# Two-layer decoder pass with four mixing branches and a gated feed-forward network

A Trainium2 kernel in Tile, and a series of changes to it. Each change is traced through the code, then its result is given.

The kernel keeps the transposed activations in `perm` as F32R high and low parts, `xh` and `xl`, and `layer` runs over them twice. `wload` stages each weight block it is given in `wst`, `act.copy` writes its high part `wh` and `dve.tensor_sub` its remainder `wl`, and `mm3` forms a product from three matmuls into PSUM. `mtile` and `mtiles` produce projections in two column chunks, in tiles of PSUM tag `g`; the PSUM tags `g` and `a` have four one-bank slots each. Attention, convolution, pooling and top-k work uses SBUF tiles in tagged pools, and `rows_gemm` adds the output and feed-forward products into the rows `x`. Data dependencies between tiles, and the slot count of each tag, order the whole program.

## The inputs

The reference program's inputs, by name, type and shape:

~~~text
x_prompt: float32 [1, 512, 1024]
x_sample: float32 [8, 16, 1024]
cache_a_ckv: float32 [2, 8, 512, 128]
cache_a_krope: float32 [2, 8, 512, 32]
cache_b_k: float32 [2, 8, 512, 4, 64]
cache_b_v: float32 [2, 8, 512, 4, 64]
cache_b_kidx: float32 [2, 8, 512, 32]
state_pool: float32 [2, 8, 15, 256]
state_conv: float32 [2, 8, 30, 256]
state_ffn: float32 [2, 8, 2, 5632]
rel_bias: float32 [32, 4]
ln_in_g: float32 [1024]
ln_in_b: float32 [1024]
w_in: float32 [2, 1024, 6148]
a_q_norm: float32 [2, 192]
a_kv_norm: float32 [2, 128]
a_w_qup: float32 [2, 192, 384]
a_w_kvup: float32 [2, 128, 512]
pool_w: float32 [2, 4, 64, 64]
pool_scale: float32 [2, 256]
conv_w: float32 [2, 31, 256]
conv_b: float32 [2, 256]
conv_ln_g: float32 [2, 256]
conv_ln_b: float32 [2, 256]
w_branch: float32 [2, 4, 256, 1024]
w_out: float32 [2, 1024, 1024]
ln1_g: float32 [2, 1024]
ln1_b: float32 [2, 1024]
w_up: float32 [2, 1024, 5632]
ffn_conv_w: float32 [2, 3, 5632]
ffn_conv_b: float32 [2, 5632]
w_down: float32 [2, 2816, 1024]
ln2_g: float32 [2, 1024]
ln2_b: float32 [2, 1024]
~~~

## The kernel

This version passes the check below. Parts that the changes do not touch are left out, as marked.

~~~python
import math
import numpy as np
import concourse.bass as bass
import concourse.tile as tile
from concourse import mybir
F32 = mybir.dt.float32
F32R = mybir.dt.float32r
AF = mybir.ActivationFunctionType
ALU = mybir.AluOpType
AX = mybir.AxisListType
PSUM = bass.MemoryType.PSUM
DRAM = bass.MemoryType.DRAM
L = 2
D = 1024
TP = 512
NS = 8
TS = 16
T = 640
NT = 5
NJ = 22
DFF = 2816
ALPHA = (2 * L) ** 0.25
EPS = 1e-5
A_SCALE = 96 ** -0.5
B_SCALE = 0.125
IDX_SCALE = (4 ** -0.5) * (32 ** -0.5)
NEG = -1.0e30
GONE = -3.0e38
CUT = -2.0e38
CH = ((0, 384), (384, 640))
G2W = 356
PC_PS, PC_CB, PC_LG, PC_LB, PC_CW, PC_FW, PC_FB = 0, 2, 4, 6, 8, 70, 202
NPC = 246
def body(tc, I, O):
    nc = tc.nc
    pe, act, dve, pool, sp = nc.tensor, nc.scalar, nc.vector, nc.gpsimd, nc.sync
    stack = []
    def open_pool(name, **kw):
        cm = tc.tile_pool(name=name, **kw)
        p = cm.__enter__()
        stack.append(cm)
        return p, cm
    def close_pool(cm):
        cm.__exit__(None, None, None)
    perm, perm_cm = open_pool("perm", bufs=1)
    psg, psg_cm = open_pool("psg", bufs=1, space=PSUM)
    dram, dram_cm = open_pool("dram", bufs=1, space=DRAM)
    uid = [0]
    def mk(p, tag, cols, bufs=1, dt=F32, parts=128):
        uid[0] += 1
        return p.tile([parts, cols], dt, name=f"{tag}_{uid[0]}", tag=tag, bufs=bufs)
    def gps():
        return mk(psg, "g", 512, 4)
    def aps():
        return mk(psg, "a", 512, 4)
    xh = [perm.tile([128, 8, b - a], F32R, name=f"xh{i}") for i, (a, b) in enumerate(CH)]
    xl = [perm.tile([128, 8, b - a], F32R, name=f"xl{i}") for i, (a, b) in enumerate(CH)]
    ident = perm.tile([128, 128], F32, name="ident")
    rep4 = perm.tile([128, 4, 128], F32, name="rep4")
    rep2 = perm.tile([128, 2, 128], F32, name="rep2")
    bm4 = perm.tile([128, 128], F32, name="bm4")
    bm2 = perm.tile([128, 128], F32, name="bm2")
    topm = perm.tile([128, 128], F32, name="topm")
    vis0 = perm.tile([128, 128], F32, name="vis0")
    cosT = perm.tile([128, NT, 16], F32, name="cosT")
    sinT = perm.tile([128, NT, 16], F32, name="sinT")
    half = perm.tile([128, 16], F32, name="half")
    invw = perm.tile([128, 34], F32, name="invw")
    biasP = dram.tile([4, 128, 512], F32, name="biasP")
    biasS = dram.tile([4, 128, 640], F32, name="biasS")
    vtab = dram.tile([4, 384], F32, name="vtab")
    xd = [[dram.tile([128, D], F32, name=f"xd{i}_{t}") for t in range(NT)] for i in range(L)]
    bkd = [[dram.tile([128, T], F32, name=f"bkd{i}_{k}") for k in range(2)] for i in range(L)]
    bqd = [[dram.tile([128, T], F32, name=f"bqd{i}_{k}") for k in range(2)] for i in range(L)]
    bvd = [[dram.tile([128, 256], F32, name=f"bvd{i}_{t}") for t in range(NT)] for i in range(L)]
    for dst, src in (
        (ident, I["ident"]), (rep4, I["rep4"]), (rep2, I["rep2"]), (bm4, I["bm4"]), (bm2, I["bm2"]),
        (topm, I["topm"]), (cosT, I["cos_t"]), (sinT, I["sin_t"]),
        (invw, I["invw"]),
    ):
        sp.dma_start(dst, src)
    dve.memset(vis0, 0.0)
    dve.memset(vis0[0:64, 64:128], NEG)
    pool.memset(half, -0.5)
    flip = [0]
    def cp(dst, src):
        flip[0] ^= 1
        if flip[0]:
            act.copy(dst, src)
        else:
            dve.tensor_copy(dst, src)
    def rsqrt(p, var, n, scale=None):
        r = mk(p, "rs", 4, 4)
        dve.tensor_scalar(r[:, :n], var, 1.0 if scale is None else scale, EPS, op0=ALU.mult, op1=ALU.add)
        pool.tensor_tensor(r[:, :n], r[:, :n], half[:, :n], op=ALU.pow)
        return r
    def wload(src, cols=1024, p=None, nb=3):
        with tc.high_priority(offset=4000):
            st = mk(perm, "wst", 1024, 3)
            sp.dma_start(st[:, :cols], src)
            wh = mk(p or perm, "wh", 1024, nb, F32R)
            act.copy(wh[:, :cols], st[:, :cols])
            wl = mk(p or perm, "wl", 1024, nb, F32R)
            dve.tensor_sub(wl[:, :cols], st[:, :cols], wh[:, :cols].bitcast(F32))
        return wh, wl
    def mm3(ps, ah, al, bh, bl, first, last):
        pe.matmul(ps, lhsT=ah, rhs=bh, start=first, stop=False)
        pe.matmul(ps, lhsT=ah, rhs=bl, start=False, stop=False)
        pe.matmul(ps, lhsT=al, rhs=bh, start=False, stop=last)
    def mtile(src):
        wh, wl = wload(src)
        out = []
        for c, (a, b) in enumerate(CH):
            ps = gps()[:, : b - a]
            for k in range(8):
                mm3(ps, wh[:, k * 128 : k * 128 + 128], wl[:, k * 128 : k * 128 + 128],
                    xh[c][:, k, :], xl[c][:, k, :], k == 0, k == 7)
            out.append(ps)
        return out
    def mtiles(srcs):
        ws = [wload(s) for s in srcs]
        out = [[] for _ in srcs]
        for c, (a, b) in enumerate(CH):
            for i, (wh, wl) in enumerate(ws):
                ps = gps()[:, : b - a]
                for k in range(8):
                    mm3(ps, wh[:, k * 128 : k * 128 + 128], wl[:, k * 128 : k * 128 + 128],
                        xh[c][:, k, :], xl[c][:, k, :], k == 0, k == 7)
                out[i].append(ps)
        return out
    def xcol(t):
        return (0, t * 128) if t < 3 else (1, (t - 3) * 128)
    def ln_rows(p, z, t, gb, dests):
        st = mk(p, "bst", 12, 2)
        for h in range(2):
            dve.bn_stats(st[:, h * 6 : h * 6 + 6], z[:, h * 512 : h * 512 + 512])
        mv = mk(p, "bmv", 2, 2)
        dve.bn_aggr(mv, st.rearrange("p (c s) -> p c s", c=2))
        r = rsqrt(p, mv[:, 1:2], 1)
        dve.scalar_tensor_tensor(z, z, mv[:, 0:1], gb[:, 0, :], op0=ALU.subtract, op1=ALU.mult)
        dve.scalar_tensor_tensor(z, z, r[:, 0:1], gb[:, 1, :], op0=ALU.mult, op1=ALU.add)
        for d in dests:
            sp.dma_start(d, z)
    def x_transpose(z, t):
        c, o = xcol(t)
        for h in range(2):
            ps = aps()
            for k in range(4):
                pe.transpose(ps[:, k * 128 : k * 128 + 128], z[:, (h * 4 + k) * 128 : (h * 4 + k) * 128 + 128], ident)
            pv = ps.rearrange("p (k n) -> p k n", k=4)
            hi = xh[c][:, h * 4 : h * 4 + 4, o : o + 128]
            act.copy(hi, pv)
            dve.tensor_sub(xl[c][:, h * 4 : h * 4 + 4, o : o + 128], pv, hi.bitcast(F32))
    pre, pre_cm = open_pool("pre", bufs=1)
    oh = pre.tile([32, 384], F32, name="oh")
    sp.dma_start(oh, I["onehot"])
    rb = pre.tile([32, 4], F32, name="rb")
    sp.dma_start(rb, I["rel_bias"])
    rev = pre.tile([128, 128], F32, name="rev")
    sp.dma_start(rev, I["rev"])
    rev16 = pre.tile([128, 128], F32, name="rev16")
    sp.dma_start(rev16, I["rev16"])
    own = pre.tile([128, 128], F32, name="own")
    sp.dma_start(own, I["own"])
    gbi = pre.tile([128, 2, D], F32, name="gbi")
# ... lines 166 to 173 left out
    vs = pre.tile([4, 384], F32, name="vs")
# ... lines 175 to 200 left out
                          nw.unsqueeze(1).to_broadcast([128, NS, 16]), op=ALU.add)
        sp.dma_start(biasS[h], bs)
    close_pool(pre_cm)
    for l in range(L):
        layer(tc, l, I, O, locals())
    close_pool(dram_cm)
    close_pool(psg_cm)
    close_pool(perm_cm)
def layer(tc, l, I, O, E):
    nc = tc.nc
    pe, act, dve, pool, sp = nc.tensor, nc.scalar, nc.vector, nc.gpsimd, nc.sync
    mk, gps, aps, cp, rsqrt, wload, mm3, mtile, mtiles = (
        E[k] for k in ("mk", "gps", "aps", "cp", "rsqrt", "wload", "mm3", "mtile", "mtiles"))
    xh, xl, ident = E["xh"], E["xl"], E["ident"]
    rep4, rep2, bm4, bm2 = E["rep4"], E["rep2"], E["bm4"], E["bm2"]
    xcol, ln_rows, x_transpose = E["xcol"], E["ln_rows"], E["x_transpose"]
    biasP, biasS, xd, bkd, bqd, bvd = (E[k] for k in ("biasP", "biasS", "xd", "bkd", "bqd", "bvd"))
    topm, vis0, cosT, sinT, invw = (E[k] for k in ("topm", "vis0", "cosT", "sinT", "invw"))
    def op(nm, side="left"):
        cm = tc.tile_pool(name=f"{nm}{l}", bufs=1, side=side, reuse_waits="tile")
        return cm.__enter__(), lambda: cm.__exit__(None, None, None)
    prm, close_prm = op("prm")
    pc = mk(prm, "pc", NPC)
    sp.dma_start(pc, I["pc"][l])
    accp, close_accp = op("acc")
    acc = [mk(accp, f"acc{m}", T) for m in range(8)]
    bh, bl = [None] * 4, [None] * 4
    def branch_tiles(p, ns):
        for n in ns:
            bh[n] = [mk(p, f"bh{n}{k}", T, 1, F32R) for k in range(2)]
            bl[n] = [mk(p, f"bl{n}{k}", T, 1, F32R) for k in range(2)]
    brc, close_brc = op("brc")
    branch_tiles(brc, (2, 3, 0))
    at, close_at = op("at")
    gp, close_gp = op("gp")
    mq, close_mq = op("mq")
    cv, close_cv = op("cv")
    def cache():
        return mk(at, "ca", 512, 4)
    def evac(dst, pair, scale=None):
        for ps, (a, b) in zip(pair, CH):
            if scale is not None:
                act.mul(dst[:, a:b], ps, scale)
            else:
                cp(dst[:, a:b], ps)
    def split_out(n, k, cols, src, scale=None, rows=slice(0, 128)):
        hi = bh[n][k][rows, cols]
        if scale is None:
            act.copy(hi, src)
            dve.tensor_sub(bl[n][k][rows, cols], src, hi.bitcast(F32))
        else:
            act.activation(hi, src, AF.Copy, scale=scale)
            dve.scalar_tensor_tensor(bl[n][k][rows, cols], src, scale, hi.bitcast(F32), op0=ALU.mult, op1=ALU.subtract)
    def s3(ap):
        return ap.rearrange("p (s q) -> p s q", s=NS)
    ac = []
    uc = mtiles([I["wa"][l, 8 + i] for i in range(3)]) + [mtile(I["wa"][l, 11])]
    for k in range(2):
        ep_ = mk(cv, "cep", 542, 2)
        es_ = mk(cv, "ces", NS * 46, 2)
        esv = s3(es_)
        pool.memset(ep_[:, 0:30], 0.0)
        sp.dma_start(esv[:, :, 0:30], I["st_conv"][l, k])
        pa, pg = uc[2 * k], uc[2 * k + 1]
        act.mul(ep_[:, 30:414], pa[0], 0.5)
        act.mul(ep_[:, 414:542], pa[1][:, 0:128], 0.5)
        act.mul(esv[:, :, 30:46], s3(pa[1][:, 128:256]), 0.5)
        th = mk(cv, "cacc", T, 2)
        for ps, (a, b) in zip(pg, CH):
            act.activation(th[:, a:b], ps, AF.Tanh, scale=0.5)
        dve.scalar_tensor_tensor(ep_[:, 30:542], th[:, 0:TP], 1.0, ep_[:, 30:542], op0=ALU.add, op1=ALU.mult)
        dve.scalar_tensor_tensor(esv[:, :, 30:46], s3(th[:, TP:T]), 1.0, esv[:, :, 30:46], op0=ALU.add, op1=ALU.mult)
        sp.dma_start(O["p_conv"][l, k], ep_[:, 512:542])
        sp.dma_start(O["s_conv"][l, k], esv[:, :, 16:46])
        a_ = th
        as_ = s3(a_[:, TP:T])
        for j in range(31):
            w = pc[:, PC_CW + k * 31 + j : PC_CW + k * 31 + j + 1]
            if j == 0:
                bcol = pc[:, PC_CB + k : PC_CB + k + 1]
                dve.tensor_scalar(a_[:, 0:TP], ep_[:, 0:TP], w, bcol, op0=ALU.mult, op1=ALU.add)
                dve.tensor_scalar(as_, esv[:, :, 0:16], w, bcol, op0=ALU.mult, op1=ALU.add)
            else:
                dve.scalar_tensor_tensor(a_[:, 0:TP], ep_[:, j : j + TP], w, a_[:, 0:TP], op0=ALU.mult, op1=ALU.add)
                dve.scalar_tensor_tensor(as_, esv[:, :, j : j + 16], w, as_, op0=ALU.mult, op1=ALU.add)
        ac.append(a_)
    ix, close_ix = op("ix")
    gq = mk(ix, "gq", 320)
    sp.dma_start(gq, I["gq"][l].partition_broadcast(128))
    ckvt = mk(mq, "ckvt", 128)
    wtok = mk(at, "wtok", NT * 4)
    ckvT = mk(mq, "ckvT", T)
    krT = mk(mq, "krT", T)
    cq0 = mk(ix, "cq0", T)
    cq1 = mk(ix, "cq1", T)
    g2 = [aps() if t < 4 else gps() for t in range(NT)]
    for kp in range(4):
        wh, wl = wload(I["w2"][l, kp], 2 * G2W)
        for kk in range(2):
            k = kp * 2 + kk
            for t in range(NT):
                c, o = xcol(t)
                ps = g2[t][:, :G2W]
                mm3(ps, xh[c][:, k, o : o + 128], xl[c][:, k, o : o + 128],
                    wh[:, kk * G2W : kk * G2W + G2W], wl[:, kk * G2W : kk * G2W + G2W], k == 0, k == 7)
    for t in range(NT):
        tm = mk(ix, "tm", G2W, 2)
        act.copy(tm, g2[t][:, :G2W])
        ss = mk(ix, "ss", 2, 2)
        junk = mk(ix, "jk", 192, 1)
        act.activation(junk, tm[:, 0:192], AF.Square, accum_out=ss[:, 0:1])
        act.activation(junk[:, 0:128], tm[:, 192:320], AF.Square, accum_out=ss[:, 1:2])
        dve.tensor_scalar(ss[:, 0:1], ss[:, 0:1], 128.0 / 192.0, None, op0=ALU.mult)
        r = rsqrt(ix, ss, 2, 1.0 / 128.0)
        cqn = mk(ix, "cqn", 192, 2)
        dve.scalar_tensor_tensor(cqn, tm[:, 0:192], r[:, 0:1], gq[:, 0:192], op0=ALU.mult, op1=ALU.mult)
        ck = mk(ix, "ck", 128, 2) if t < 4 else ckvt
        dve.scalar_tensor_tensor(ck, tm[:, 192:320], r[:, 1:2], gq[:, 192:320], op0=ALU.mult, op1=ALU.mult)
        pool.tensor_scalar(wtok[:, t * 4 : t * 4 + 4], tm[:, 352:356], IDX_SCALE, None, op0=ALU.mult)
        kr = mk(ix, "kr", 128, 2)
        rt = mk(ix, "rt", 64, 2)
        x1, x2 = tm[:, 320:336], tm[:, 336:352]
        pool.tensor_tensor(rt[:, 0:16], x1, cosT[:, t, :], op=ALU.mult)
        pool.tensor_tensor(rt[:, 16:32], x2, sinT[:, t, :], op=ALU.mult)
        pool.tensor_tensor(rt[:, 32:48], x1, sinT[:, t, :], op=ALU.mult)
        pool.tensor_tensor(rt[:, 48:64], x2, cosT[:, t, :], op=ALU.mult)
        pool.tensor_tensor(kr[:, 0:16], rt[:, 0:16], rt[:, 16:32], op=ALU.subtract)
        pool.tensor_tensor(kr[:, 16:32], rt[:, 32:48], rt[:, 48:64], op=ALU.add)
        pool.tensor_copy(kr[:, 32:128].rearrange("p (r d) -> p r d", r=3),
                         kr[:, 0:32].unsqueeze(1).to_broadcast([128, 3, 32]))
        if t < 4:
            sp.dma_start(O["p_krope"][l, t * 128 : t * 128 + 128], kr[:, 0:32])
            sp.dma_start(O["p_ckv"][l, t * 128 : t * 128 + 128], ck)
        else:
            sp.dma_start(O["s_krope"][l], kr[:, 0:32])
            sp.dma_start(O["s_ckv"][l], ck)
# ... lines 337 to 350 left out
    def qup(m):
        out = []
        for a, b in CH:
            ps = gps()[:, : b - a]
            pe.matmul(ps, lhsT=wq[:, m * 128 : m * 128 + 128], rhs=cq0[:, a:b], start=True, stop=False)
            pe.matmul(ps, lhsT=wq1[0:64, m * 128 : m * 128 + 128], rhs=cq1[0:64, a:b], start=False, stop=True)
            out.append(ps)
        return out
# ... lines 359 to 373 left out
    qidx = mk(ix, "qidx", T)
    evac(qidx, mtile(I["wa"][l, 0]))
    kidx = mk(ix, "kidx", T)
    evac(kidx, mtile(I["wa"][l, 1]))
    sp.dma_start(O["p_kidx"][l], kidx[0:32, 0:TP])
    sp.dma_start(O["s_kidx"][l], kidx[0:32, TP:T])
    wk = [mk(at, f"wk{i}", w) for i, w in enumerate((256, 384, 512, T))]
    for qt in range(1, 4):
        W = 128 * (qt + 1)
        w_ = wk[qt - 1]
        for h in range(4):
# ... lines 385 to 391 left out
            if h == 0:
                dve.tensor_scalar(w_, rl, w, None, op0=ALU.mult)
            else:
                dve.scalar_tensor_tensor(w_, rl, w, w_, op0=ALU.mult, op1=ALU.add)
        dve.memset(w_[0:64, W - 64 : W], NEG)
# ... lines 397 to 408 left out
    for h in range(4):
# ... lines 410 to 420 left out
        if h == 0:
            dve.tensor_scalar(w_, rl, w, None, op0=ALU.mult)
        else:
            dve.scalar_tensor_tensor(w_, rl, w, w_, op0=ALU.mult, op1=ALU.add)
    dve.tensor_tensor(w_[:, 512:T], w_[:, 512:T], topm, op=ALU.add)
    close_ix()
    pm, close_pm = op("pm")
    for k in range(2):
        pu = mtile(I["wa"][l, 6 + k])
        ext = mk(pm, "pt", 775, 4)
        sev = ext[:, 527:775].rearrange("p (s j) -> p s j", s=NS)
        pool.memset(ext[:, 0:15], 0.0)
        sp.dma_start(sev[:, :, 0:15], I["st_pool"][l, k])
        act.copy(ext[:, 15:399], pu[0])
        act.copy(ext[:, 399:527], pu[1][:, 0:128])
        act.copy(sev[:, :, 15:31], s3(pu[1][:, 128:256]))
        sp.dma_start(O["p_pool"][l, k], ext[:, 512:527])
        sp.dma_start(O["s_pool"][l, k], sev[:, :, 16:31])
        levels = []
        prev, off = ext, 1
        for i in range(2 if k == 0 else 4):
            sm = mk(pm, "pt", 775, 4)
            lo = 2 * off - 1
# ... lines 444 to 464 left out
    for t in range(NT):
        tcl = slice(t * 128, t * 128 + 128)
        ps = aps()[:, 0:256]
        pe.transpose(ps[:, 0:128], ac[0][:, tcl], ident)
        pe.transpose(ps[:, 128:256], ac[1][:, tcl], ident)
        st = mk(cl, "cst", 6, 2)
        dve.bn_stats(st, ps)
# ... lines 472 to 477 left out
        for k in range(2):
            pe.transpose(pv[:, k * 128 : k * 128 + 128], n_[:, k * 128 : k * 128 + 128], ident)
            act.activation(ac[k][:, tcl], pv[:, k * 128 : k * 128 + 128], AF.Identity,
                           scale=pc[:, PC_LG + k : PC_LG + k + 1], bias=pc[:, PC_LB + k : PC_LB + k + 1])
    for k in range(2):
        th = mk(cl, "th", T, 1)
        act.activation(th, ac[k], AF.Tanh, scale=0.5)
        dve.scalar_tensor_tensor(th, th, 1.0, ac[k], op0=ALU.add, op1=ALU.mult)
        split_out(3, k, slice(0, T), th, 0.5)
    close_cl()
    close_cv()
    m2, close_m2 = op("m2")
    for k in range(2):
        b_ = mk(m2, "P", T, 3)
        evac(b_, mtile(I["wa"][l, 2 + k]))
        sp.dma_start(O["p_bk"][l, k], b_[:, 0:TP])
        sp.dma_start(O["s_bk"][l, k], b_[:, TP:T])
        sp.dma_start(bkd[l][k], b_)
    for k in range(2):
        b_ = mk(m2, "P", T, 3)
        evac(b_, mtile(I["wa"][l, 4 + k]), B_SCALE)
        sp.dma_start(bqd[l][k], b_)
    g1 = [aps() if t < 4 else gps() for t in range(NT)]
    for kp in range(2):
        wh, wl = wload(I["w1"][l, kp])
        for kk in range(4):
            k = kp * 4 + kk
            for t in range(NT):
                c, o = xcol(t)
                mm3(g1[t][:, :256], xh[c][:, k, o : o + 128], xl[c][:, k, o : o + 128],
                    wh[:, kk * 256 : kk * 256 + 256], wl[:, kk * 256 : kk * 256 + 256], k == 0, k == 7)
    for t in range(NT):
        b_ = mk(m2, "P", T, 3)[:, 0:256]
        cp(b_, g1[t][:, :256])
        dst = O["p_bv"][l, t * 128 : t * 128 + 128] if t < 4 else O["s_bv"][l]
        sp.dma_start(dst, b_)
        sp.dma_start(bvd[l][t], b_)
    prow = mk(m2, "prow", 192)
    sp.dma_start(prow, I["prow"])
    srow = mk(m2, "srow", 640)[0:8]
    sp.dma_start(srow, I["srow"])
    wkv = mk(m2, "wkv", 512)
    sp.dma_start(wkv, I["wkvup"][l])
# ... lines 521 to 532 left out
    def col():
        return mk(at, "col", 1, 12)
    def soft(P, W, src_ops):
        sm = col()
        src_ops(sm)
        rc = col()
        dve.reciprocal(rc, sm)
        dve.tensor_scalar(P[:, :W], P[:, :W], rc, None, op0=ALU.mult)
    def transposed(P, n, PT):
        for b0 in range(0, n, 4):
            nb = min(4, n - b0)
            ps = aps()
            for b in range(nb):
                pe.transpose(ps[:, b * 128 : b * 128 + 128], P[:, (b0 + b) * 128 : (b0 + b) * 128 + 128], ident)
            cp(PT[:, b0 * 128 : (b0 + nb) * 128], ps[:, : nb * 128])
        return PT
    def negmax(srcs):
        ms = col()
        if len(srcs) == 1:
            dve.tensor_reduce(ms, srcs[0], axis=AX.X, op=ALU.max, negate=True)
        else:
            m2_ = mk(at, "col2", 2, 4)
            for i, s_ in enumerate(srcs):
                dve.tensor_reduce(m2_[:, i : i + 1], s_, axis=AX.X, op=ALU.max, negate=True)
            dve.tensor_reduce(ms, m2_, axis=AX.X, op=ALU.min)
        mb = col()
        dve.tensor_scalar(mb, ms, A_SCALE, None, op0=ALU.mult)
        return mb
    def pt(nm, p):
        return mk(p, nm, T, 3)
    for qt in range(4):
        W = 128 * (qt + 1)
        qs = slice(qt * 128, qt * 128 + 128)
        po = aps()
        for h in range(4):
# ... lines 568 to 572 left out
            pe.matmul(ps, lhsT=qn[k][ns, qs], rhs=kn[k][ns, 0:W], start=False, stop=False)
            pe.matmul(ps[:, W - 64 : W], lhsT=prow[32 * h : 32 * h + 1, 0:128], rhs=prow[32 * h : 32 * h + 1, 128:192],
                      start=False, stop=True, tile_position=(32 * h, 0))
            mb = negmax([ps])
            P = pt("P", m2)
            soft(P, W, lambda sm: act.activation(P[:, :W], ps, AF.Exp, scale=A_SCALE, bias=mb, accum_out=sm))
            PT = transposed(P, qt + 1, mk(m2, "PT", T, 2))
# ... lines 580 to 601 left out
    for p in range(4):
# ... lines 603 to 617 left out
        pe.matmul(pn, lhsT=qb[:, rows], rhs=krT[:, TP:T], start=False, stop=False)
        pe.matmul(pn, lhsT=srow[:, rows], rhs=srow[:, 512:640], start=False, stop=True)
        mb = negmax([ps, pn])
        P = pt("P", m2)
# ... lines 622 to 625 left out
        PT = transposed(P, 5, mk(m2, "PT", T, 2))
# ... lines 627 to 645 left out
    def gate(m, n, p):
        pg = mtile(I["wg"][l, n, m])
        g_ = mk(p, "gt", T, 2)
        for ps, (a, b) in zip(pg, CH):
            act.activation(g_[:, a:b], ps, AF.Tanh, scale=0.5)
        return g_
    def branch(m, n, p, g_, dst):
        with tc.high_priority(offset=4000):
# ... lines 654 to 656 left out
            act.copy(wh, st)
            wl = mk(p, "wbl", 256, 2, F32R)
            dve.tensor_sub(wl, st, wh.bitcast(F32))
        for a, b in CH:
            ps = gps()[:, : b - a]
            for k in range(2):
                o = k * 128
                mm3(ps, wh[:, o : o + 128], wl[:, o : o + 128], bh[n][k][:, a:b], bl[n][k][:, a:b], k == 0, k == 1)
            dve.scalar_tensor_tensor(dst[:, a:b], g_[:, a:b], 1.0, ps, op0=ALU.add, op1=ALU.mult)
    def phase(n):
        for m in range(8):
            g_ = gate(m, n, gp)
            if n == 2:
                branch(m, n, gp, g_, acc[m])
            else:
                branch(m, n, gp, g_, g_)
                pool.tensor_tensor(acc[m], acc[m], g_, op=ALU.add)
# ... lines 674 to 678 left out
    for i in range(4):
        for r_ in range(17 if i == 3 else 16):
            m8 = mk(at, "m8", 8, 4)
            dve.max(out=m8, in_=wk[i])
            dve.match_replace(out=wk[i], in_to_replace=m8, in_values=wk[i], imm_value=GONE)
        dve.tensor_scalar(wk[i], wk[i], CUT, NEG, op0=ALU.is_gt, op1=ALU.mult)
    def dsa_soft(parts, comb, P):
        W = sum(w for _, w in parts)
# ... lines 687 to 692 left out
        if len(parts) == 1:
            mb = m2_[:, 0:1]
        else:
            mb = col()
            dve.tensor_reduce(mb, m2_, axis=AX.X, op=ALU.min)
# ... lines 698 to 709 left out
    for k in range(2):
        po = aps()
        for hf in range(2):
# ... lines 713 to 716 left out
            for qt in range(4):
                W = 128 * (qt + 1)
                qs = slice(qt * 128, qt * 128 + 128)
                cb = mk(ds, "cb", T, 2)
                pool.tensor_tensor(cb[:, :W], bi[:, 512 - W : 512], wk[qt - 1] if qt else vis0, op=ALU.add)
                ps = aps()[:, :W]
                pe.matmul(ps, lhsT=bq[k][ns, qs], rhs=bk[k][ns, 0:W], start=True, stop=True)
                P = pt("P", ds)
                dsa_soft([(ps, W)], cb, P)
                PT = transposed(P, qt + 1, pt("PT", ds))
# ... lines 727 to 736 left out
    for k in range(2):
        PTs = []
        for hf in range(2):
# ... lines 740 to 751 left out
            P = pt("P", ds)
# ... lines 753 to 785 left out
        ml.append(l_)
    close_r2()
    close_brc()
    close_accp()
    dx, close_dx = op("dx")
    x = [mk(dx, f"x{t}", D) for t in range(NT)]
    for t in range(NT):
        sp.dma_start(x[t], xd[l][t])
    ep, close_ep = op("ep")
    def rows_gemm(parts, hh, hl, src, after):
        for pi, kps in enumerate(parts):
            lastp = pi == len(parts) - 1
            ks = [k for kp in kps for k in (2 * kp, 2 * kp + 1)]
            def add(ps, t, hf):
                zs = x[t][:, hf * 512 : hf * 512 + 512]
                if pi == 0:
                    dve.scalar_tensor_tensor(zs, zs, ALPHA, ps, op0=ALU.mult, op1=ALU.add)
                else:
                    dve.tensor_tensor(zs, zs, ps, op=ALU.add)
            def unit(ps, t, k, w):
                ts_ = slice(t * 128, t * 128 + 128)
                o = (k % 2) * 512
                mm3(ps, hh[k][:, ts_], hl[k][:, ts_], w[0][:, o : o + 512], w[1][:, o : o + 512], k == ks[0], k == ks[-1])
            if not lastp:
                for hf in range(2):
                    pst = [aps() if t < 4 else gps() for t in range(NT)]
                    for kp in kps:
                        w = wload(src(kp, hf))
                        for k in (2 * kp, 2 * kp + 1):
                            for t in range(NT):
                                unit(pst[t], t, k, w)
                                if k == ks[-1]:
                                    add(pst[t], t, hf)
            else:
                ws = [[wload(src(kp, hf), p=ep, nb=4) for kp in kps] for hf in range(2)]
                for t in range(NT):
                    for hf in range(2):
                        ps = aps()
                        for k in ks:
                            unit(ps, t, k, ws[hf][(k - ks[0]) // 2])
                        add(ps, t, hf)
                    after(t)
            yield pi
    gb = mk(dx, "gb", 2 * D).rearrange("p (i d) -> p i d", i=2)
    sp.dma_start(gb, I["ln1"][l].partition_broadcast(128))
    def after1(t):
        ln_rows(dx, x[t], t, gb, [])
        x_transpose(x[t], t)
    for _ in rows_gemm([[0, 1], [2, 3]], mh, ml, lambda kp, hf: I["wo"][l, hf, kp], after1):
        pass
    sf = mk(ep, "sf", 44 * 16)
    sp.dma_start(sf, I["st_ffn"][l])
    sfv = sf.rearrange("p (j s i) -> p j s i", j=44, s=NS)
    nf = mk(ep, "nf", 44 * 18)
    nfv = nf.rearrange("p (j i) -> p j i", j=44)
    hh, hl = {}, {}
    first = mtiles([I["wu"][l, jj] for jj in (0, NJ, 1)])
    def up(j):
        accs = []
        for i_, jj in enumerate((j, NJ + j)):
            pu = first[2 * j + i_] if 2 * j + i_ < 3 else mtile(I["wu"][l, jj])
            ext = mk(ep, "ext", 658, 2)
            sev = ext[:, 514:658].rearrange("p (s i) -> p s i", s=NS)
            pool.memset(ext[:, 0:2], 0.0)
            pool.tensor_copy(sev[:, :, 0:2], sfv[:, jj])
            act.copy(ext[:, 2:386], pu[0])
            act.copy(ext[:, 386:514], pu[1][:, 0:128])
            act.copy(sev[:, :, 2:18], s3(pu[1][:, 128:256]))
            pool.tensor_copy(nfv[:, jj, 0:2], ext[:, 512:514])
            pool.tensor_copy(s3(nfv[:, jj, 2:18]), sev[:, :, 16:18])
            ac = mk(ep, "uac", 656, 2)
            wc = [pc[:, PC_FW + jj * 3 + i : PC_FW + jj * 3 + i + 1] for i in range(3)]
            act.activation(ac, ext[:, 2:658], AF.Identity, scale=wc[2], bias=pc[:, PC_FB + jj : PC_FB + jj + 1])
            for i in (1, 0):
                dve.scalar_tensor_tensor(ac, ext[:, i : i + 656], wc[i], ac, op0=ALU.mult, op1=ALU.add)
            accs.append(ac)
        va_, ga_ = accs
        th = mk(ep, "eth", 656, 1)
        act.activation(th, ga_, AF.Tanh, scale=0.5)
        dve.scalar_tensor_tensor(ga_, th, 1.0, ga_, op0=ALU.add, op1=ALU.mult)
        hv = th[:, 0:T]
        dve.scalar_tensor_tensor(hv[:, 0:TP], ga_[:, 0:TP], 0.5, va_[:, 0:TP], op0=ALU.mult, op1=ALU.mult)
        g3 = ga_[:, 512:656].rearrange("p (s i) -> p s i", s=NS)
        v3 = va_[:, 512:656].rearrange("p (s i) -> p s i", s=NS)
        dve.scalar_tensor_tensor(s3(hv[:, TP:T]), g3[:, :, 2:18], 0.5, v3[:, :, 2:18], op0=ALU.mult, op1=ALU.mult)
        h_ = mk(df, "hh", T, 9, F32R)
        l_ = mk(df, "hl", T, 9, F32R)
        act.copy(h_, hv)
        dve.tensor_sub(l_, hv, h_.bitcast(F32))
        hh[j], hl[j] = h_, l_
    gb2 = mk(dx, "gb", 2 * D).rearrange("p (i d) -> p i d", i=2)
    sp.dma_start(gb2, I["ln2"][l].partition_broadcast(128))
    def after2(t):
        last = l == L - 1
        dst = O["y"][t * 128 : t * 128 + 128, :] if last else xd[l + 1][t]
        ln_rows(dx, x[t], t, gb2, [dst])
        if not last:
            x_transpose(x[t], t)
    parts = [[0, 1, 2], [3, 4, 5], [6, 7, 8], [9, 10]]
    run = rows_gemm(parts, hh, hl, lambda kp, hf: I["wd"][l, hf, kp], after2)
    for kps in parts:
        for kp in kps:
            up(2 * kp)
            up(2 * kp + 1)
        next(run)
    for _ in run:
        pass
    sp.dma_start(O["ffn"][l], nf)
    close_ep()
    close_dx()
    close_df()
    close_prm()
def _bucket(rel):
    f = np.float32
    n = np.abs(rel)
    nf = np.maximum(n, 1).astype(f)
    large = 8 + (np.log(nf / f(8)) / f(math.log(16)) * f(8)).astype(np.int32)
    large = np.minimum(large, 15)
    return np.where(rel > 0, 16, 0) + np.where(n < 8, n, large)
def _constants():
    f = np.float32
    C = {}
    C["ident"] = np.eye(128, dtype=f)
    r = np.arange(128)
    C["rep4"] = np.stack([((r[:, None] // 32 == h) & (r[:, None] % 32 == r[None, :] % 32)) for h in range(4)], 1).astype(f)
    C["rep2"] = np.stack([((r[:, None] // 64 == h) & (r[:, None] % 64 == r[None, :] % 64)) for h in range(2)], 1).astype(f)
    s = r // 16
# ... lines 913 to 917 left out
    for i in range(128):
        free = np.flatnonzero(~same[i])[:4]
        top[i, free] = [3.0e38, 2.9e38, 2.8e38, 2.7e38]
    C["topm"] = top
    prow = np.zeros((128, 192), f)
    prow[:, 0:64] = 1.0
    prow[:, 128:192] = NEG
    C["prow"] = prow
    srow = np.zeros((8, 640), f)
    for i in range(8):
        srow[i, i * 64 : i * 64 + 64] = 1.0
        srow[i, 512:640] = np.where(s == i, 0.0, NEG)
    C["srow"] = srow
    freqs = f(10000.0) ** (-np.arange(16, dtype=f) / f(16))
    pos = np.concatenate([np.arange(TP), np.tile(TP + np.arange(TS), NS)]).astype(f)
    ang = pos[:, None] * freqs[None, :]
    cos, sin = np.cos(ang).astype(f), np.sin(ang).astype(f)
    C["cos_t"] = np.ascontiguousarray(cos.reshape(NT, 128, 16).transpose(1, 0, 2))
    C["sin_t"] = np.ascontiguousarray(sin.reshape(NT, 128, 16).transpose(1, 0, 2))
    C["cos_c"] = np.ascontiguousarray(np.tile(np.concatenate([cos, cos], 1), (1, 4)).T)
    C["sin_c"] = np.ascontiguousarray(np.tile(np.concatenate([-sin, sin], 1), (1, 4)).T)
# ... lines 939 to 951 left out
def _lay(inp):
    A = {k: np.asarray(v) for k, v in inp.items()}
    f = np.float32
    R = dict(_constants())
# ... lines 956 to 959 left out
    def mt(w_, cols):
        s_ = w_[:, :, cols]
        return s_.reshape(L, 8, 128, 128).transpose(0, 2, 1, 3).reshape(L, 128, 1024)
    def rng(o, n=128):
        return np.arange(o, o + n)
    tiles = [rng(off["qi"]), np.tile(rng(off["ki"], 32), 4)]
# ... lines 966 to 968 left out
    for k in range(2):
        tiles += [rng(off["ca"] + 128 * k), rng(off["cg"] + 128 * k)]
    R["wa"] = c(np.stack([mt(w, t) for t in tiles], 1))
    cols2 = np.concatenate([rng(0, 352), rng(off["wi"], 4)])
    R["w2"] = c(w[:, :, cols2].reshape(L, 4, 2, 128, G2W).transpose(0, 1, 3, 2, 4).reshape(L, 4, 128, 2 * G2W))
# ... lines 974 to 978 left out
    R["wd"] = c(A["w_down"].reshape(L, 11, 2, 128, 2, 512).transpose(0, 4, 1, 3, 2, 5).reshape(L, 2, 11, 128, 1024))
    R["wu"] = c(A["w_up"].reshape(L, 8, 128, 44, 128).transpose(0, 3, 2, 1, 4).reshape(L, 44, 128, 1024))
    R["gq"] = c(np.concatenate([A["a_q_norm"], A["a_kv_norm"]], 1))
    qw = A["a_w_qup"].reshape(L, 192, 4, 96)
# ... lines 983 to 998 left out
    def ch(a, n):
        return a.reshape(L, n, 128).transpose(0, 2, 1)
# ... lines 1001 to 1022 left out
_OUT = dict(
# ... lines 1024 to 1046 left out
def kernel(**inputs):
    import concourse.bacc as bacc
    from concourse.bass_utils import run_bass_kernel_spmd
    lay = _lay(inputs)
    nc = bacc.Bacc("TRN2", target_bir_lowering=False, num_devices=1)
    I = {k: nc.dram_tensor(f"in_{k}", v.shape, mybir.dt.from_np(v.dtype), kind="ExternalInput").ap() for k, v in lay.items()}
    O = {k: nc.dram_tensor(f"out_{k}", s, F32, kind="ExternalOutput").ap() for k, s in _OUT.items()}
    with tile.TileContext(nc) as tc:
        body(tc, I, O)
    r = run_bass_kernel_spmd(nc, [{f"in_{k}": v for k, v in lay.items()}], core_ids=[0])
    return _unlay({k: np.asarray(r.results[0][f"out_{k}"]) for k in _OUT})
~~~

## The check

Each version is built for the chip and then run in the instruction-level simulator with its race detector on. The run must end, and the outputs must be finite and agree with the reference within bounds. A version can fail by a data race (a PSUM bank conflict among them), a semaphore race, a deadlock, NaN or inf, wrong values, a read of memory that it has not written, or a refusal by the build. The simulator fills memory that was never written with NaN and refuses most reads of bytes that still belong to an earlier tile. Tile gives a tile its slot at its first write; tiles of one tag take their slots in the order in which the code first writes them, while other ready work may be reordered; a deadlock over slots is found when the kernel is built.

## Change 1, to the kernel above

~~~diff
--- before.py
+++ after.py
@@ -254,7 +254,7 @@
     def s3(ap):
         return ap.rearrange("p (s q) -> p s q", s=NS)
     ac = []
-    uc = mtiles([I["wa"][l, 8 + i] for i in range(3)]) + [mtile(I["wa"][l, 11])]
+    uc = mtiles([I["wa"][l, 8 + i] for i in range(4)])
     for k in range(2):
         ep_ = mk(cv, "cep", 542, 2)
         es_ = mk(cv, "ces", NS * 46, 2)
~~~

The change computes all four `I["wa"]` tiles of `uc` in one `mtiles` call instead of three there and the fourth through `mtile`. Two things are to be checked: whether the four `wload` results can obtain their `wh` and `wl` slots while `mtiles` still needs the earlier ones for its second chunk, and whether the eight `g` tiles can cycle through four PSUM slots given when the `k` loop reads them.

`mtiles` runs `ws = [wload(s) for s in srcs]` first, so four `wh` tiles are written for three slots (`nb=3`). Pair 0 is read at `i = 0` of chunk 0 and again at `i = 0` of chunk 1; pairs 1 and 2 are last read later in chunk 1. The fourth `act.copy(wh[:, :cols], st[:, :cols])` therefore waits for the matmuls of chunk 1, `i = 0`.

The `g` tiles are first written in code order: chunk 0 for `i = 0, 1, 2, 3`, then chunk 1. A slot for the fifth does come free, since `act.mul(ep_[:, 30:414], pa[0], 0.5)` needs only the first tile. The fourth must still be first written before the fifth, and its opening matmul takes `lhsT=ah` from the fourth `wh`.

The circle closes: the fourth `wh` waits for pair 0, pair 0 for the fifth `g` tile, that tile for the fourth `g` tile, and the fourth `g` tile for the fourth `wh`. All three `wh` slots stay held.

Verdict: it deadlocks.

Result: the version deadlocked.

~~~text
DeadlockException: Deadlock detected!
Tile wh_91_476 (needed by I-477, InstTensorCopy from kernel.py::102) is waiting for a slot of tag 'wh' of pool 'perm' (bufs=3); all of that tag's slots are held by wh_82_458, wh_85_464, wh_88_470.
Tile wst_125_920 (needed by I-921, InstDMACopy from kernel.py::100) is waiting for a slot of tag 'wst' of pool 'perm' (bufs=3); all of that tag's slots are held by wst_119_848, wst_122_884, wst_90_474.
Tile wbs_618_3163 (needed by I-3164, InstDMACopy from kernel.py::655) is waiting for a slot of tag 'wbs' of pool 'gp0' (bufs=2); all of that tag's slots are held by wbs_596_3001, wbs_607_3082.
Tile wbh_597_3003 (needed by I-3004, InstTensorCopy from kernel.py::657) is waiting for a slot of tag 'wbh' of pool 'gp0' (bufs=2); all of that tag's slots are held by wbh_575_2841, wbh_586_2922.
[cut]
~~~

## Change 2, to the kernel above

~~~diff
--- before.py
+++ after.py
@@ -839,7 +839,7 @@
     nf = mk(ep, "nf", 44 * 18)
     nfv = nf.rearrange("p (j i) -> p j i", j=44)
     hh, hl = {}, {}
-    first = mtiles([I["wu"][l, jj] for jj in (0, NJ, 1)])
+    first = mtiles([I["wu"][l, jj] for jj in (0, NJ, 1, NJ + 1)])
     def up(j):
         accs = []
         for i_, jj in enumerate((j, NJ + j)):
~~~

The change adds the `NJ + 1` tile of `I["wu"]` to the `mtiles` call that fills `first`, leaving `up` as it was. Two things are to be checked: whether the `g` tiles in `first` are all released in time under the test `2 * j + i_ < 3`, and whether four weight pairs can pass through the `wh` and `wl` slots of `perm` in the order `mtiles` uses them.

For `j = 1, i_ = 1` the test compares 3 with 3 and is false, so `up` calls `mtile` for `NJ + 1` again and nothing reads `first[3]`. A slot is released when all accesses of its tile are done. The two unread `g` tiles have only their 24 matmuls each, so they would give their slots back. The other six are read by the `act.copy` lines of `up`. This costs work but holds no slot.

`mtiles` loads four pairs before its chunk loop, and `wh` in `perm` has three slots. The first `wh` is last read at chunk 1, `i = 0`, and the other two later in chunk 1, so the fourth `wh` cannot be written before those matmuls. Their `g` tile is the fifth of the call. Tiles of one tag are first written in code order, so the fourth, chunk 0 at `i = 3`, must come before it, and its opening matmul reads the fourth `wh`.

Fourth `wh`, fifth `g` tile, fourth `g` tile, fourth `wh`: each waits for the next, with all three `wh` slots held by pairs 0, 1 and 2.

Verdict: it deadlocks.

Result: the version deadlocked.

~~~text
DeadlockException: Deadlock detected!
Tile ext_1329_7055 (needed by I-7056, InstMemset from kernel.py::849) is waiting for a slot of tag 'ext' of pool 'ep0' (bufs=2); all of that tag's slots are held by ext_1322_7022, ext_1324_7034.
Tile wh_1311_6816 (needed by I-6817, InstTensorCopy from kernel.py::102) is waiting for a slot of tag 'wh' of pool 'perm' (bufs=3); all of that tag's slots are held by wh_1302_6798, wh_1305_6804, wh_1308_6810.
Tile wst_1348_7212 (needed by I-7213, InstDMACopy from kernel.py::100) is waiting for a slot of tag 'wst' of pool 'perm' (bufs=3); all of that tag's slots are held by wst_1310_6814, wst_1331_7067, wst_1341_7144.
If the tiles on a line above must be live at the same time, raise bufs= for their tag or give some of them another tag.
  line 1054, in kernel: with tile.TileContext(nc) as tc:
~~~

## Change 3, to the kernel above

~~~diff
--- before.py
+++ after.py
@@ -100,7 +100,7 @@
             sp.dma_start(st[:, :cols], src)
             wh = mk(p or perm, "wh", 1024, nb, F32R)
             act.copy(wh[:, :cols], st[:, :cols])
-            wl = mk(p or perm, "wl", 1024, nb, F32R)
+            wl = mk(p or perm, "wl", 1024, nb if p else 2, F32R)
             dve.tensor_sub(wl[:, :cols], st[:, :cols], wh[:, :cols].bitcast(F32))
         return wh, wl
     def mm3(ps, ah, al, bh, bl, first, last):
@@ -254,7 +254,7 @@
     def s3(ap):
         return ap.rearrange("p (s q) -> p s q", s=NS)
     ac = []
-    uc = mtiles([I["wa"][l, 8 + i] for i in range(3)]) + [mtile(I["wa"][l, 11])]
+    uc = mtiles([I["wa"][l, 8 + i] for i in range(4)])
     for k in range(2):
         ep_ = mk(cv, "cep", 542, 2)
         es_ = mk(cv, "ces", NS * 46, 2)
@@ -839,11 +839,11 @@
     nf = mk(ep, "nf", 44 * 18)
     nfv = nf.rearrange("p (j i) -> p j i", j=44)
     hh, hl = {}, {}
-    first = mtiles([I["wu"][l, jj] for jj in (0, NJ, 1)])
+    first = mtiles([I["wu"][l, jj] for jj in (0, NJ, 1, NJ + 1)])
     def up(j):
         accs = []
         for i_, jj in enumerate((j, NJ + j)):
-            pu = first[2 * j + i_] if 2 * j + i_ < 3 else mtile(I["wu"][l, jj])
+            pu = first[2 * j + i_] if j < 2 else mtile(I["wu"][l, jj])
             ext = mk(ep, "ext", 658, 2)
             sev = ext[:, 514:658].rearrange("p (s i) -> p s i", s=NS)
             pool.memset(ext[:, 0:2], 0.0)
@@ -853,7 +853,7 @@
             act.copy(sev[:, :, 2:18], s3(pu[1][:, 128:256]))
             pool.tensor_copy(nfv[:, jj, 0:2], ext[:, 512:514])
             pool.tensor_copy(s3(nfv[:, jj, 2:18]), sev[:, :, 16:18])
-            ac = mk(ep, "uac", 656, 2)
+            ac = mk(ep, "uac", 656, 3)
             wc = [pc[:, PC_FW + jj * 3 + i : PC_FW + jj * 3 + i + 1] for i in range(3)]
             act.activation(ac, ext[:, 2:658], AF.Identity, scale=wc[2], bias=pc[:, PC_FB + jj : PC_FB + jj + 1])
             for i in (1, 0):
~~~

The change gives `wl` two slots in `perm`, passes four sources to both `mtiles` calls, lets `up` read `first` for `j < 2`, and gives `uac` three slots. Two things are to be checked: whether `mtiles` can obtain a fourth `wh` and `wl` before its second chunk releases the first, and whether the eight `g` tiles of each call get their four slots in an order their readers can free.

Both calls write four `wh` tiles for three slots and four `wl` tiles for two. In the `uc` call the third `wl` must wait for the first `wl`, and the fourth `wh` for the first `wh`. Both belong to pair 0, last read by the matmuls of chunk 1, `i = 0`. Chunk 0, `i = 2` can open its `g` tile with `lhsT=ah` from the third `wh`, but stops at the matmul with `lhsT=al`, which needs the missing `wl`.

Chunk 1, `i = 0` writes the fifth `g` tile. `act.mul(ep_[:, 30:414], pa[0], 0.5)` can free a slot for it, but the fourth `g` tile must be first written earlier, and its opening matmul reads the fourth `wh`.

So the third `wl` and the fourth `wh` wait for pair 0, pair 0 for the fifth `g` tile, that for the fourth, and that for the fourth `wh`. Two `wl` and three `wh` slots stay held. The call for `first` contains the same circle but stands later; `j < 2` makes `up` read `first[3]` in place of one `mtile` call after it, and `uac` is another tag.

Verdict: it deadlocks.

Result: the version deadlocked.

~~~text
DeadlockException: Deadlock detected!
Tile wl_89_472 (needed by I-473, InstTensorTensor from kernel.py::104) is waiting for a slot of tag 'wl' of pool 'perm' (bufs=2); all of that tag's slots are held by wl_83_460, wl_86_466.
Tile wst_122_884 (needed by I-885, InstDMACopy from kernel.py::100) is waiting for a slot of tag 'wst' of pool 'perm' (bufs=3); all of that tag's slots are held by wst_119_848, wst_87_468, wst_90_474.
Tile wh_91_476 (needed by I-477, InstTensorCopy from kernel.py::102) is waiting for a slot of tag 'wh' of pool 'perm' (bufs=3); all of that tag's slots are held by wh_82_458, wh_85_464, wh_88_470.
Tile wbs_618_3163 (needed by I-3164, InstDMACopy from kernel.py::655) is waiting for a slot of tag 'wbs' of pool 'gp0' (bufs=2); all of that tag's slots are held by wbs_596_3001, wbs_607_3082.
[cut]
~~~

## Change 4, to the kernel above

~~~diff
--- before.py
+++ after.py
@@ -100,7 +100,7 @@
             sp.dma_start(st[:, :cols], src)
             wh = mk(p or perm, "wh", 1024, nb, F32R)
             act.copy(wh[:, :cols], st[:, :cols])
-            wl = mk(p or perm, "wl", 1024, nb, F32R)
+            wl = mk(p or perm, "wl", 1024, nb if p else 2, F32R)
             dve.tensor_sub(wl[:, :cols], st[:, :cols], wh[:, :cols].bitcast(F32))
         return wh, wl
     def mm3(ps, ah, al, bh, bl, first, last):
~~~

The change gives `wl` two slots instead of three when `wload` allocates from `perm`, leaving `wh` and the calls that pass a pool unchanged. Two things are to be checked: whether `mtiles` with three sources can finish a use of the first `wl` before the third must be written, and whether the `g` slots allow the matmul order which that requires.

Three sources put three `wh` tiles in three slots and three `wl` tiles in two. The third `wl` waits for the first, last read at chunk 1, `i = 0`. Chunk 0, `i = 2` stands before that in the code and reads the third `wl`, but `mm3` opens its tile with `pe.matmul(ps, lhsT=ah, rhs=bh, start=first, stop=False)`, which reads only `wh` and `xh`. The third `g` tile thus gets its slot without the third `wl`.

The `g` order is chunk 0 at `i = 0, 1, 2`, then chunk 1 at `i = 0`: four tiles for four slots. The fourth needs none of the first three released. Its 24 matmuls read pair 0 and can be scheduled while the third tile's sum stands open. A `g` tile of 512 FP32 fills one bank, and the Trainium skill's PSUM page limits the clearing by a group's first matmul to its own bank, so the open sum survives.

The first `wl` is then released, the third is written, and chunk 0, `i = 2` finishes. `mtile` needs one pair per call, the `w2` and `w1` loops and the earlier parts of `rows_gemm` use each pair before they load the next, and the last part of `rows_gemm` passes `p=ep`.

Verdict: it passes the check.

Result: the version passed the check.
